# A change to a kernel

A Trainium2 kernel in Tile. Each change is traced through the code before it is run; then its result is given, and at the end why.

## The inputs

From the reference program:

~~~python
D_MODEL = 1024
BATCH = 1
SEQ = 1024
DEPTH = 1
DEC_BATCH = 1
DEC_SEQ = 1024
PAST_LEN = 128
N_MEM = 256
DA_HEADS = 4
DA_DH = D_MODEL // 16
DA_DV = 2 * DA_DH
DA_W = DA_HEADS * DA_DV
CV_W = D_MODEL // 4
CONV_K = 3
MX_HEADS = 4
MX_DH = D_MODEL // 16
MX_W = MX_HEADS * MX_DH
MIX_W = DA_W + CV_W + MX_W
QK_W = 2 * DA_HEADS * DA_DH
SPLITS = (QK_W, QK_W, DA_W, DA_W, CV_W, CV_W, CV_W, CV_W, MX_W, MX_W)
IN_W = sum(SPLITS)
ROPE_THETA = 500000.0
ROT_DIM = DA_DH // 4
Q_BLOCK = 128
ALPHA = (2 * DEPTH) ** 0.25
BETA = (8 * DEPTH) ** -0.25
LN_EPS = 1e-5
kernel_name = "hybrid_diffattn_shortconv_memxattn_encoder"
_first_inputs = setup_inputs
_narrow_inputs = setup_inputs
~~~

The reference program's inputs, by name, type and shape:

~~~text
x_prompt: float32 [1, 1024, 1024]
x_sample: float32 [1, 1024, 1024]
mem_prompt: float32 [1, 256, 1024]
mem_sample: float32 [1, 256, 1024]
in_ln_g: float32 [1024]
in_ln_b: float32 [1024]
w_in: float32 [1, 1024, 3584]
w_mem_kv: float32 [1, 1024, 512]
lam_q1: float32 [1, 64]
lam_k1: float32 [1, 64]
lam_q2: float32 [1, 64]
lam_k2: float32 [1, 64]
subln_g: float32 [1, 128]
conv_w: float32 [1, 3, 256]
w_o: float32 [1, 1024, 1024]
ln_g: float32 [1, 1024]
ln_b: float32 [1, 1024]
~~~

## The kernel

This version passes the check below. Parts that the changes do not touch are left out, as marked.

~~~python
import heapq
import math
from contextlib import ExitStack
import numpy as np
import concourse.bass as bass
import concourse.tile as tile
from concourse import mybir
from concourse.masks import make_identity
from concourse._compat import with_exitstack
F32 = mybir.dt.float32
F32R = mybir.dt.float32r
AF = mybir.ActivationFunctionType
ALU = mybir.AluOpType
AX = mybir.AxisListType
PSUM = bass.MemoryType.PSUM
DRAM = bass.MemoryType.DRAM
P = 128
D = 1024
S = 1024
HS = 512
KB = D // P
H = 4
DH = 64
NMEM = 256
ROT = 16
THETA = 500000.0
ALPHA = 2.0 ** 0.25
EPS = 1e-5
LAM_INIT = 0.8 - 0.6 * math.exp(0.0)
QSCALE = DH ** -0.5
Q0, K0, V0, G0 = 0, 512, 1024, 1536
CB, CC, CH, CG = 2048, 2304, 2560, 2816
QM, GM = 3072, 3328
MKV = 3584
X1, X2, X3 = 3000, 4200, 6200
PD = 1000
TX = (8600, 10600, 14400, 16400, 20500, 22500, 26500, 28500)
TN, TM = 2300, 4500
N0, N1 = 19700, 34000
P2 = 2000
WS = 2500, 5000
W0, W1 = 2500, 1500
LAG = 2200
FD = 800
RD = 2500
MD = 800
XB = 2600
RP = 162000
WP, WP1 = 4500, 9000
PARK, PGAP = (0, 3, 6, 9, 12, 16), 12000
GD = 3500
WD = 2600
SETS = (("Q", 4), ("K", 4), ("V", 4), ("G", 4), ("CB", 2), ("CC", 2), ("CH", 2), ("CG", 2),
        ("QM", 2), ("GM", 2), ("MK", 2), ("MV", 2))
TILE = {}
# ... lines 56 to 58 left out
NT = len(TILE)
SWAP = list(range(8, 16)) + list(range(8)) + list(range(16, 32))
MEMORDER = (0, 2, 1, 3)
def rope_tables():
    inv = (np.float32(THETA) ** (-np.arange(0, ROT, 2, dtype=np.float32) / np.float32(ROT))).astype(np.float32)
    ang = np.arange(S, dtype=np.float32)[:, None] * inv[None, :]
    cos, sin = np.cos(ang).astype(np.float32).T, np.sin(ang).astype(np.float32).T
    out = np.zeros((P, 2, S), np.float32)
    out[:, 0] = 1.0
    for r in (0, DH):
        out[r:r + 8, 0], out[r + 8:r + 16, 0] = cos, cos
        out[r:r + 8, 1], out[r + 8:r + 16, 1] = -sin, sin
    return out
class Flow:
    def __init__(self):
        self.t, self.n, self.due = 0.0, 0, []
    def pe(self, ns):
        self.t += ns
        while self.due and self.due[0][0] <= self.t:
            heapq.heappop(self.due)[2]()
    def after(self, ns, fn):
        done = []
        def once():
            if not done:
                done.append(True)
                fn()
        self.n += 1
        heapq.heappush(self.due, (self.t + ns, self.n, once))
        return once
    def flush(self):
        while self.due:
            self.t = max(self.t, self.due[0][0])
            heapq.heappop(self.due)[2]()
@with_exitstack
def encoder(ctx, tc, x0, x1, xt1, memt, wt, wo, cols, lam4, rope, ln_rows, y0, y1):
    nc = tc.nc
    X, Y = (x0, x1), (y0, y1)
    fl = Flow()
    after = fl.after
    ctx.enter_context(tc.manual_schedule())
    pool = ctx.enter_context(tc.tile_pool(name="sb", bufs=1))
    dram = ctx.enter_context(tc.tile_pool(name="dr", bufs=1, space=DRAM))
    psS = ctx.enter_context(tc.tile_pool(name="psS", bufs=2, space=PSUM))
    psF = ctx.enter_context(tc.tile_pool(name="psF", bufs=1, space=PSUM))
    psX = ctx.enter_context(tc.tile_pool(name="psX", bufs=1, space=PSUM))
    psO = ctx.enter_context(tc.tile_pool(name="psO", bufs=1, space=PSUM))
    BUFS = dict(wraw=2, wh=2, wl=2, kh=2, kl=2, qh=3, ql=3, vh=2, vl=2, e0=8, ev=5, gt=2, og=2, r0=4, small=16)
    def sb(shape, dt, tag, name):
        return pool.tile(shape, dt, tag=tag, name=name, bufs=BUFS.get(tag, 1))
    def bank(shape, name):
        return psX.tile(shape, F32, tag="x", name=name)
    dma = nc.sync.dma_start
    V, G, A, T = nc.vector, nc.gpsimd, nc.scalar, nc.tensor
    def hi_of(out, x, scale=1.0):
        G.tensor_scalar(out, x, scale, 1.0, op0=ALU.mult, op1=ALU.mult)
    def lo_of(out, x, hi, eng=None):
        (eng or V).tensor_tensor(out, x, hi.bitcast(F32), op=ALU.subtract)
    def flat(t, offset, ap):
        return bass.AP(tensor=t.tensor, offset=t.offset + offset, ap=ap)
    const = {}
    def constants():
        ident = const["ident"] = pool.tile([P, P], F32, name="ident")
        make_identity(nc, ident)
        ones = const["ones"] = pool.tile([P, 1], F32, name="ones")
        G.memset(ones, 1.0)
        mhalf = const["mhalf"] = pool.tile([P, 8], F32, name="mhalf")
        G.memset(mhalf, -0.5)
        ccol = const["ccol"] = pool.tile([P, 32], F32, name="ccol")
        dma(ccol, cols)
        lamt = const["lamt"] = sb([P, 4, DH], F32, "gt", "lamt")
        dma(lamt, flat(lam4, 0, [[0, P], [DH, 4], [1, DH]]))
        const["rope"] = sb([P, 2, S], F32, "rope", "ropet")
    def small_constants():
        ccol, lamt = const["ccol"], const["lamt"]
        gain = const["gain"] = pool.tile([P, 1], F32, name="gain")
        V.tensor_scalar(gain, ccol[:, 22:23], 0.5 * (1.0 - LAM_INIT), None, op0=ALU.mult)
        cwh = const["cwh"] = pool.tile([P, 2, 3], F32, name="cwh")
# ... lines 136 to 139 left out
        ls = pool.tile([P, 2], F32, name="ls")
        V.reduce_sum(ls, lpr, axis=AX.X)
        le = pool.tile([P, 2], F32, name="le")
        lam = pool.tile([P, 1], F32, name="lam")
        lamneg = const["lamneg"] = pool.tile([P, 1], F32, name="lamneg")
        def close():
            V.tensor_scalar(lam, le[:, 0:1], le[:, 1:2], LAM_INIT, op0=ALU.subtract, op1=ALU.add)
            V.tensor_scalar(lamneg, lam, -1.0, None, op0=ALU.mult)
        after(3000, lambda: A.activation(le, ls, AF.Exp))
        after(6000, close)
    def dt_(shape, name):
        return dram.tile(shape, F32, name=name)
# ... lines 152 to 159 left out
    r_d = [dt_([S, D], f"res{g}") for g in range(2)]
    h_d = [dt_([KB, 2, P, HS], f"h{i}") for i in range(2)]
    stats = [pool.tile([P, 2, 8], F32, name=f"st{g}") for g in range(2)]
    hT, W = {}, {}
    def new_hT(half):
        for k in range(KB):
            for n in "hl":
                hT[n, k, half] = sb([P, HS], F32R, f"{n}{k}_{half}", f"hT{n}{k}_{half}")
    def row_stats(g, t, xt):
        st = stats[g]
        bs = sb([P, 2, 6], F32, "small", "bs")
# ... lines 171 to 177 left out
        def finish():
            G.tensor_tensor(st[:, 1, t:t + 1], nm[:, 1:2], const["mhalf"][:, 0:1], op=ALU.pow)
            G.tensor_tensor(st[:, 0, t:t + 1], nm[:, 0:1], st[:, 1, t:t + 1], op=ALU.mult)
        after(PD, finish)
    xs = []
    def load_x(t):
        xs.append(sb([P, D], F32, ("kh", "kh", "kl", "kl", "cy", "th", "vh", "vl")[t], "x"))
        dma(xs[t], X[0][t * P:(t + 1) * P, :])
    def norm_tile(t):
        st = stats[0]
        A.activation(xs[t], xs[t], AF.Identity, bias=st[:, 0, t:t + 1], scale=st[:, 1, t:t + 1])
    def norm_transpose(half, kb):
        gcol, bcol = const["ccol"][:, 0:8], const["ccol"][:, 8:16]
        pt = psS.tile([P, S], F32, tag="s", name="pt")[:, 0:HS]
        for i in range(4):
            T.transpose(pt[:, i * P:(i + 1) * P], xs[4 * half + i][:, kb * P:(kb + 1) * P], const["ident"])
        hf = sb([P, HS], F32, "ev", "hf")
        A.activation(hf, pt, AF.Identity, bias=bcol[:, kb:kb + 1], scale=gcol[:, kb:kb + 1])
        hi_of(hT["h", kb, half], hf)
        lo_of(hT["l", kb, half], hf, hT["h", kb, half])
        fl.pe(440)
    def keep_stats():
        def turn():
            pw = bank([16, P], "pst")
            T.transpose(pw, stats[1].rearrange("p i t -> p (i t)"), const["ident"])
            rw = sb([16, P], F32, "ev", "strw")
            A.activation(rw, pw, AF.Copy)
            fl.pe(110)
            after(800, lambda: dma(st_d.rearrange("i (t c) -> (i t) c", c=P), rw))
        extra.append((fl.t, turn))
    def stats_step(t):
        x = sb([P, D], F32, "cu" if t % 2 else "cy", "xs")
        dma(x, X[1][t * P:(t + 1) * P, :])
        def run():
            row_stats(1, t, x)
            if t == 7:
                after(3000, keep_stats)
        after(5000, run)
    def park_rows(half, kb):
        gcol, bcol = const["ccol"][:, 0:8], const["ccol"][:, 8:16]
        c = slice(half * HS, half * HS + HS)
        if kb == 0:
            rowsh[half] = sb([P, 2, HS], F32, "vm", "strow")
            dma(rowsh[half], flat(st_d, half * HS, [[0, P], [S, 2], [1, HS]]))
        rows, tag = rowsh[half], ("kmh", "kml")[kb % 2]
        x = sb([P, HS], F32, "ev", "xt")
        dma(x, xt1[kb * P:(kb + 1) * P, c])
        gk, bk = gcol[:, kb:kb + 1], bcol[:, kb:kb + 1]
        shift = sb([P, HS], F32, tag, "shift")
        def begin():
            A.activation(shift, rows[:, 0], AF.Identity, bias=bk, scale=gk)
            V.scalar_tensor_tensor(x, x, gk, rows[:, 1], op0=ALU.mult, op1=ALU.mult)
        def close():
            G.tensor_tensor(x, x, shift, op=ALU.add)
            hi = sb([P, HS], F32R, tag, "hhi")
            hi_of(hi, x)
            def low():
                V.tensor_tensor(x, x, hi.bitcast(F32), op=ALU.subtract)
                after(2000, lambda: dma(h_d[half][kb, 0], hi.bitcast(F32)))
                after(2000, lambda: dma(h_d[half][kb, 1], x))
            after(X3 - X2, low)
        after(X1, begin)
        after(X2, close)
    rowsh = {}
    def fetch_rows(half, gap):
        new_hT(half)
        def step(kb):
            for i, n in enumerate("hl"):
                dma(hT[n, kb, half].bitcast(F32), h_d[half][kb, i])
        for kb in range(KB):
            after(kb * gap, lambda kb=kb: step(kb))
    raws, split, parked, sets = {}, {}, {}, [0]
    def weights_load(key, c=slice(0, D)):
# ... lines 251 to 262 left out
            raws[key] = sb([P, D], F32, "wraw", "wraw")
        elif c.start == 0:
            return
        dma(raws[key][:, c], wt[TILE[key]][:, c])
    def weights_split(key, eng=None, parts=1):
        if key not in split:
            weights_load(key)
# ... lines 270 to 294 left out
                def park():
                    for d, t in zip(pd, (wh, wl)):
                        dma(d, t.bitcast(F32))
                    parked[key] = pd
                after(WP1 if fillers.i < n_first else WP, park)
    class Fillers:
        def __init__(self, items):
            self.items = items
            self.i = self.k = self.bank = 0
            self.tiles = [(it[0], it[1]) if it[0] not in ("do", "out", "pair") else None for it in items]
        def done(self):
            return self.i >= len(self.items)
        def deep(self):
            return until[7] <= self.i < until[9]
        def ahead(self, i):
            out = []
            for key in self.tiles[i:]:
                if key is not None and (not out or out[-1] != key):
                    out.append(key)
                if len(out) == 3:
                    break
            return out
        def step(self):
            while not self.done() and self.items[self.i][0] == "do":
                self.items[self.i][1]()
                self.i += 1
            if self.done():
                return False
            name, j, g, half = self.items[self.i]
            if name == "pair":
                pairs[j].step(self.k // 4, self.k % 4)
                self.k += 1
                if self.k == 28:
                    self.i += 1
                    self.k = 0
                return True
            if name == "out":
                outs[j].passes(half, self.k)
                self.k += 1
                if self.k == KB:
                    self.i += 1
                    self.k = 0
                return True
            key = (name, j)
            if self.k == 0:
                keys = self.ahead(self.i)
                for old in [o for o in split if o not in (keys if self.deep() else keys[:2])]:
                    del split[old]
                weights_split(key)
                self.keys = keys
                self.ps = self.next_bank(f"p{name}")
            wh, wl = split[key]
            kb, ps = self.k, self.ps
            k = slice(kb * P, (kb + 1) * P)
            if name in ("MK", "MV"):
                hh, hl = memh[kb][:, 0], memh[kb][:, 1]
            else:
                hh, hl = hT["h", kb, half], hT["l", kb, half]
            T.matmul(ps, wh[:, k], hh, start=kb == 0, stop=False)
            T.matmul(ps, wh[:, k], hl, start=False, stop=False)
            T.matmul(ps, wl[:, k], hh, start=False, stop=kb == KB - 1)
            self.k += 1
            if self.k == 1:
                if self.i == 3:
                    after(2600, lambda key=self.keys[1]: weights_split(key))
                elif len(self.keys) > 1:
                    weights_split(self.keys[1], None if self.tiles[self.i] == self.tiles[self.i - 1] or self.i < n_first else V)
                if len(self.keys) > 2 and (self.keys[2] not in parked or self.deep()):
                    load = lambda key=self.keys[2]: weights_load(key)
                    load() if self.i < n_first else after(WD, load)
            if self.k == KB:
                self.i += 1
                self.k = 0
                EVAC[name](ps, j, g, half)
            fl.pe(650)
            return True
        def next_bank(self, name):
            self.bank ^= 1
            return psF.tile([P, HS], F32, tag=f"f{self.bank}", name=name)
        def left(self):
            return sum(KB for it in self.items[self.i:] if it[0] != "do") - self.k
    def store(dst, src, ns=1500):
        after(ns, lambda: dma(dst, src))
    QT, KT = {}, {}
    def rotated(ps, half, scale, outs):
# ... lines 380 to 384 left out
        hi, lo = outs
        def join():
            G.tensor_tensor(sw, sw, r[:, 1, c], op=ALU.mult)
            G.tensor_tensor(t, t, sw, op=ALU.add)
            after(RD, lambda: A.activation(hi, t, AF.Copy, scale=scale))
            after(RD + 1000, lambda: V.scalar_tensor_tensor(
                lo, t, scale, hi.bitcast(F32), op0=ALU.mult, op1=ALU.subtract))
        after(1500, join)
    def evac_q(ps, j, g, half):
        QT[g, j, half] = [sb([P, HS], F32R, tag, tag) for tag in ("qh", "ql")]
        rotated(ps, half, QSCALE, QT[g, j, half])
    def evac_k(ps, j, g, half):
        if (g, j) not in KT:
            KT[g, j] = [sb([P, S], F32R, tag, tag) for tag in ("kh", "kl")]
        rotated(ps, half, 1.0, [t[:, half * HS:half * HS + HS] for t in KT[g, j]])
    vhl = {}
    def evac_v(ps, j, g, half):
# ... lines 402 to 406 left out
        def turn():
            pt = bank([P, 4, P], "pvt")
            for i in range(4):
                T.transpose(pt[:, i, :], s[:, i * P:(i + 1) * P], const["ident"])
            vt = sb([P, 4, P], F32, "ev", "vt")
            A.activation(vt, pt, AF.Copy)
            after(1500, lambda: hi_of(vh, vt))
            after(3000, lambda: lo_of(vl, vt, vh))
            fl.pe(440)
        extra.append((fl.t + 3000, turn))
    def silu2(out, ps):
        th = sb([P, HS], F32, "ev", "tanh")
        A.activation(th, ps, AF.Tanh, scale=0.5)
        V.scalar_tensor_tensor(out, th, 1.0, ps, op0=ALU.add, op1=ALU.mult)
    def evac_gate(dst):
        def go(ps, j, g, half):
            s = sb([P, HS], F32, "ev", "gs")
            silu2(s, ps)
            store(dst[g][j, :, half * HS:half * HS + HS], s, 2500)
        return go
    def evac_qm(ps, j, g, half):
        if j:
            hi, lo = [sb([P, HS], F32R, tag, tag) for tag in ("qh", "ql")]
        else:
            if half == 0:
                cv["qm"] = [sb([P, S], F32R, tag, tag) for tag in ("kh", "kl")]
            hi, lo = [t[:, half * HS:half * HS + HS] for t in cv["qm"]]
        QT[g, "m", j, half] = hi, lo
        t = sb([P, HS], F32, "ev", "qms")
        A.activation(t, ps, AF.Copy, scale=QSCALE)
        after(1500, lambda: hi_of(hi, t))
        after(3000, lambda: lo_of(lo, t, hi))
    cv = {}
    def evac_cc(ps, j, g, half):
        s = sb([P, HS], F32, "ev", "ccs")
        A.activation(s, ps, AF.Copy)
        cv["c", half] = s
    def evac_ch(ps, j, g, half):
# ... lines 445 to 450 left out
        if half == 1:
# ... lines 452 to 454 left out
            for k in (1, 2):
                for i in range(2):
                    c = slice(i * HS, i * HS + HS)
                    after(1500 * (2 * k + i), lambda c=c, k=k: V.scalar_tensor_tensor(
                        y[:, c], u[:, k + c.start:k + c.stop], cwh[:, j, k:k + 1], y[:, c], op0=ALU.mult, op1=ALU.add))
    def evac_cb(ps, j, g, half):
        y = cv["y"][:, half * HS:half * HS + HS]
        V.tensor_tensor(y, ps, y, op=ALU.mult)
    def evac_cg(ps, j, g, half):
        s2 = sb([P, HS], F32, "ev", "s2")
        silu2(s2, ps)
        y = cv["y"]
        def join():
            G.tensor_tensor(s2, s2, y[:, half * HS:half * HS + HS], op=ALU.mult)
            store(mix_d[g][half][4 + j], s2, 2000)
        after(2000, join)
    memh, mraw = [], []
    def load_mem(kb):
        if kb % 2 == 0:
            mraw.append(sb([P, 2, HS], F32, ("th", "tl", "cu", "e1")[kb // 2], "mraw"))
        raw = mraw[kb // 2][:, kb % 2]
        dma(raw, memt[kb])
        memh.append([sb([P, 2, HS], F32R, "e0", "memh"), raw])
    def split_mem(kb):
        t, raw = memh[kb]
        A.activation(t[:, 0], raw, AF.Copy)
        lo_of(t[:, 1], raw, t[:, 0])
        memh[kb] = t
    def evac_mk(ps, j, g, half):
        s = sb([P, HS], F32, "ev", "mks")
        A.activation(s, ps, AF.Copy)
        store(km_d[j], s)
    def evac_mv(ps, j, g, half):
        s = sb([P, HS], F32, "ev", "mvs")
        A.activation(s, ps, AF.Copy)
        def turn():
            pt = bank([P, 4, P], "pmt")
            for i in range(4):
                T.transpose(pt[:, i, :], s[:, i * P:(i + 1) * P], const["ident"])
            o = sb([P, 4, P], F32, "ev", "mvo")
            A.activation(o, pt, AF.Copy)
            fl.pe(440)
            store(vm_d.rearrange("t p c -> p t c")[:, :, j * P:(j + 1) * P], o)
        extra.append((fl.t + 2000, turn))
    EVAC = dict(Q=evac_q, K=evac_k, V=evac_v, G=evac_gate(g_d), CB=evac_cb, CC=evac_cc, CH=evac_ch,
                CG=evac_cg, QM=evac_qm, GM=evac_gate(gm_d), MK=evac_mk, MV=evac_mv)
    extra, busy = [], [0.0]
    def run_extra():
        while extra:
            due = min(extra, key=lambda x: x[0])
            if due[0] > fl.t or busy[0] > fl.t:
                return
            extra.remove(due)
            due[1]()
            busy[0] = fl.t + XB
    class Job:
        def __init__(self, g, h, half):
            self.g, self.h, self.half = g, h, half
            self.mem = h is None
            self.tiles, self.late = [], []
        def load_memory(self):
            g = self.g
            self.kraw = sb([P, 2, NMEM], F32, "ev", "kmraw")
            dma(self.kraw, km_d.rearrange("j p c -> p j c")[:, :, g * NMEM:(g + 1) * NMEM])
            self.vraw = sb([P, 2, NMEM], F32, "ev", "vmraw")
            dma(self.vraw, vm_d[2 * g:2 * g + 2].rearrange("t p c -> p t c"))
        def split_memory(self):
            kh, kl = sb([P, 2, NMEM], F32R, "kmh", "kmh"), sb([P, 2, NMEM], F32R, "kml", "kml")
            A.activation(kh, self.kraw, AF.Copy)
            v = sb([P, 8, 2, DH], F32R, "vm", "vmst")
            raw = self.vraw.rearrange("p t (h d) -> p (t h) d", d=DH)
            hi_of(v[:, :, 0, :], raw)
            def low():
                lo_of(kl, self.kraw, kh)
                lo_of(v[:, :, 1, :], raw, v[:, :, 0, :])
            after(LAG, low)
            self.k = kh, kl
            self.v = v
        def load_gates(self):
            self.gt = []
            for p in range(2 if self.mem else 1):
                gt = sb([P, HS], F32, "gt", "gt")
                src = gm_d[self.g][p] if self.mem else g_d[self.g][self.h]
                dma(gt, src[:, self.half * HS:self.half * HS + HS])
                self.gt.append(gt)
        def score(self, qt):
# ... lines 541 to 543 left out
            ps = [psS.tile([P, S], F32, tag="s", name="ps") for c in range(2)]
# ... lines 545 to 560 left out
            def combine():
                st = sb([P, 1], F32, "small", "ssum")
                V.reciprocal(r, sm)
                V.tensor_scalar(st, sm[:, 0:1], r[:, 1:2], const["lamneg"], op0=ALU.mult, op1=ALU.mult)
                V.tensor_copy(self.r0[:, qt:qt + 1], r[:, 0:1])
                V.scalar_tensor_tensor(e[0], e[1], st, e[0], op0=ALU.mult, op1=ALU.add)
            self.late.append(after(4500, combine))
            self.tiles.append(e[0])
            fl.pe(1400)
        def score_mem(self, qt):
            ps = psS.tile([P, S], F32, tag="s", name="ps")
# ... lines 572 to 587 left out
            def norm(h):
                if h == 0:
                    V.reciprocal(r, sm)
                s = slice(h * NMEM, (h + 1) * NMEM)
                G.tensor_scalar(e[:, s], e[:, s], r[:, h:h + 1], 1.0, op0=ALU.mult, op1=ALU.mult)
# ... lines 593 to 596 left out
        def turn(self, s):
# ... lines 598 to 600 left out
            pt = psS.tile([P, S], F32, tag="s", name="pt")
# ... lines 602 to 607 left out
            def halves():
                A.activation(th, pt, AF.Copy)
                self.t = th, tl, after(1800, lambda: lo_of(tl, pt, th))
            self.t = th, tl, after(400, halves)
            fl.pe(880)
        def av(self, s):
# ... lines 614 to 618 left out
            if s == 0 or self.mem:
                self.po = psO.tile([P, HS], F32, tag="o", name="po")
            for u in range(2):
# ... lines 622 to 626 left out
                else:
                    k, end = 2 * s + u, s == 3 and u == 1
                    vh, vl = vhl[self.g, self.h]
                    T.matmul(self.po, vh[:, k, :], th[:, c], start=k == 0, stop=False)
# ... lines 631 to 637 left out
        def end_mem(self, h):
            po, p, r0 = self.po, h // 2, (h % 2) * DH
            if h % 2 == 0:
                self.og = sb([P, HS], F32, "og", "ogm")
            og = self.og
            A.activation(og[r0:r0 + DH, :], po[DH:P, :], AF.Copy)
            V.tensor_tensor(og[r0:r0 + DH, :], po[0:DH, :], og[r0:r0 + DH, :], op=ALU.add)
            if h % 2 == 1:
                gt = self.gt[p]
                V.scalar_tensor_tensor(og, og, 0.5, gt, op0=ALU.mult, op1=ALU.mult)
                store(mix_d[self.g][self.half][6 + p], og)
        def end_head(self):
            po = self.po
            self.sq = sb([P, HS], F32, "sq", "sq")
            A.activation(self.sq, po, AF.Square)
            self.og = sb([P, HS], F32, "og", "og")
            V.scalar_tensor_tensor(self.og, po, const["gain"], self.gt[0], op0=ALU.mult, op1=ALU.mult)
            extra.append((fl.t + 5000, self.rms))
        def rms(self):
            pr = bank([P, 4], "pr")
            for i in range(4):
                T.matmul(pr[:, i:i + 1], self.sq[:, i * P:(i + 1) * P], const["ones"], start=True, stop=True)
# ... lines 660 to 662 left out
            G.tensor_tensor(ms, ms, r0, op=ALU.mult)
            G.tensor_scalar(ms, ms, 1.0, EPS, op0=ALU.mult, op1=ALU.add)
            G.tensor_tensor(ms, ms, const["mhalf"][:, 0:4], op=ALU.pow)
            G.tensor_tensor(rs, ms, r0, op=ALU.mult)
            g, h, half, og = self.g, self.h, self.half, self.og
            rd = dram.tile([4, P], F32, name=f"rd{g}_{h}_{half}")
            def rows():
                pw = bank([4, P], "pw")
                T.transpose(pw, rs, const["ident"])
                rw = sb([4, P], F32, "sq", "rw")
# ... lines 673 to 676 left out
                def spread():
                    self.rb = sb([P, HS], F32, "sq", "rb")
                    dma(self.rb, flat(rd, 0, [[0, P], [1, HS]]))
                def fin():
                    G.tensor_tensor(og, og, self.rb, op=ALU.mult)
                    store(mix_d[g][half][h], og)
                after(13500, fin)
            extra.append((fl.t + 6000, rows))
            fl.pe(100)
    def job_steps(job, prev, prev2, nxt):
        out = []
        memory = nxt and nxt.mem and not job.mem
        for s in range(4):
            if not job.mem:
                out.append([lambda s=s: job.score(s)])
            else:
                out.append([lambda i=i: job.score(i) for i in (s, s + 1)] if s % 2 == 0 else [])
            if s == 0 and prev2:
                out[-1].append(lambda: prev2.av(3))
            if s and prev:
                out[-1].append(lambda s=s: prev.av(s - 1))
            if prev and s == (0 if prev.mem else 1):
                out[-1].append(lambda: after(GD, prev.load_gates))
            out += [[], [lambda s=s: prev.turn(s)] if prev else [], [], [], []]
            if s == 1 and memory:
                out[-1].append(nxt.load_memory)
            out.append([])
            if s == 2 and memory:
                out[-1].append(nxt.split_memory)
            if s == 3 and nxt and nxt.mem and job.mem:
                out[-1].append(lambda: (setattr(nxt, "k", job.k), setattr(nxt, "v", job.v)))
        return out
    def run(steps, until):
        total = fillers.left() - sum(KB for it in fillers.items[until:] if it[0] != "do")
        done = 0
        for n, step in enumerate(steps):
            for fn in step:
                fn()
            while done < total * (n + 1) // len(steps):
                fillers.step()
                done += 1
                run_extra()
    def park_unit(n, x, dst):
        hi = sb([P, HS], F32R, ("kmh", "kml")[n % 2], "whi")
        hi_of(hi, x)
        after(1500, lambda: V.tensor_tensor(x, x, hi.bitcast(F32), op=ALU.subtract))
        def out():
            dma(dst[0], hi.bitcast(F32))
            dma(dst[1], x)
        after(3800, out)
    def park_wo(r):
        def block(t, kb, n):
            dma(t, wo[kb * P:(kb + 1) * P, n * HS:(n + 1) * HS])
            return t
        def new():
            return sb([P, HS], F32, "ev", "wob")
        xx = sb([P, 2, HS], F32, "vm", "wox")
        b11, b12 = block(xx[:, 0], r, 0), block(xx[:, 1], r, 1)
        def sums():
            yy, t2 = sb([P, 2, HS], F32, "wraw", "woy"), new()
            b22, b21 = block(yy[:, 0], r + 4, 1), block(yy[:, 1], r + 4, 0)
            def go():
                V.tensor_tensor(b22, b22, b12, op=ALU.subtract)
                G.tensor_tensor(b12, b12, b11, op=ALU.subtract)
                V.tensor_tensor(t2, b22, b11, op=ALU.add)
                V.tensor_tensor(b21, b21, t2, op=ALU.subtract)
                for i, (x, dst) in enumerate(((b22, wt_d[2, r]), (t2, wt_d[1, r]), (b21, wt_d[3, r]),
                                              (b12, wt_d[0, r]), (b11, wo_d[r, 0]))):
                    after(1500 + 2200 * i, lambda i=i, x=x, dst=dst: park_unit(i, x, dst))
            after(5000, go)
        after(1000, sums)
        for i, (kb, n) in enumerate(((r, 1), (r + 4, 0), (r + 4, 1))):
            def alone(i=i, kb=kb, n=n):
                x = block(new(), kb, n)
                after(4000, lambda: park_unit(i + 1, x, wo_d[kb, n]))
            after(21000 + 3500 * i, alone)
    resid = {}
    def park_residual(i):
        if i == 0:
            ag = resid["g"] = sb([P, D], F32, "vm", "ag")
            dma(ag, flat(ln_rows, 0, [[0, P], [1, D]]))
            resid["b"] = [sb([P, HS], F32, ("kmh", "kml")[n], "ab") for n in range(2)]
            for n in range(2):
                dma(resid["b"][n], flat(ln_rows, D + n * HS, [[0, P], [1, HS]]))
            def scale():
                for r in (ag, *resid["b"]):
                    G.tensor_scalar(r, r, ALPHA, 1.0, op0=ALU.mult, op1=ALU.mult)
            after(3500, scale)
        g, t = i // 8, i % 8
        x = sb([P, D], F32, "wraw", "xres")
        dma(x, X[g][t * P:(t + 1) * P, :])
        st = stats[g]
        after(4000, lambda: A.activation(x, x, AF.Identity, bias=st[:, 0, t:t + 1], scale=st[:, 1, t:t + 1]))
        after(5500, lambda: V.tensor_tensor(x, x, resid["g"], op=ALU.mult))
        for n in range(2):
            c = slice(n * HS, n * HS + HS)
            after(7000, lambda n=n, c=c: G.tensor_tensor(x[:, c], x[:, c], resid["b"][n], op=ALU.add))
        after(10500, lambda: dma(r_d[g][t * P:(t + 1) * P, :], x))
    def load_wo(n, gap):
        def step(kb):
            W[kb, n] = [sb([P, HS], F32R, f"{s}{kb}_{n}", f"wo{s}{kb}_{n}") for s in "hl"]
            for t, src in zip(W[kb, n], wo_d[kb, n]):
                dma(t.bitcast(F32), src)
        for kb in range(KB):
            after(kb * gap, lambda kb=kb: step(kb))
    def load_sums(i, tags):
        ts = [[sb([P, 2, HS], F32R, tag, "wot") for j in range(2)] for tag in tags]
        for j in range(2):
            for s in range(2):
                dma(ts[s][j].bitcast(F32), wt_d[i, 2 * j:2 * j + 2, s].rearrange("r p c -> p r c"))
        W["T", i] = [[ts[s][r // 2][:, r % 2] for s in range(2)] for r in range(4)]
    def load_rows():
        for name, tag, i in (("lg", "qh", 2), ("lb", "ql", 3)):
            W[name] = [sb([P, HS], F32, tag, name) for n in range(2)]
            for n in range(2):
                dma(W[name][n], flat(ln_rows, i * D + n * HS, [[0, P], [1, HS]]))
    def load_mix(g, t, tag):
        mr = sb([P, KB, P], F32, tag, "mraw")
        dma(mr, mix_d[g][t // 4].rearrange("k p c -> p k c")[:, :, (t % 4) * P:(t % 4 + 1) * P])
        return mr
    def residuals(g, p):
        i = (4 * g + p) % 3
        if i == 0:
            both = sb([P, 2, D], F32, "rope", "xr")
            xs = [both[:, 0], both[:, 1]]
        else:
            xs = [sb([P, D], F32, tag, "xr") for tag in (("cu", "cy"), ("e1", "vm"))[i - 1]]
        for j, x in enumerate(xs):
            dma(x, r_d[g][(2 * p + j) * P:(2 * p + j + 1) * P, :])
        return xs
    def stat_of(y, n, bs):
        if n == 0 and bs[0] is None:
            bs[0] = sb([P, 2, 6], F32, "small", "bso")
        V.bn_stats(bs[0][:, n, :], y[:, n * HS:n * HS + HS])
    def normalise(g, t, y, bs, mixed):
        mv = sb([P, 2], F32, "small", "mvo")
        V.bn_aggr(mv, bs)
        ve = sb([P, 1], F32, "small", "veo")
        G.tensor_scalar(ve, mv[:, 1:2], 1.0, EPS, op0=ALU.mult, op1=ALU.add)
        G.tensor_tensor(ve, ve, const["mhalf"][:, 0:1], op=ALU.pow)
        halves = [slice(n * HS, n * HS + HS) for n in range(2)]
        def out(c):
            dst = Y[g][t * P:(t + 1) * P, c]
            if g == 0 and t < 4:
                store(dst, y[:, c], 3000)
            else:
                A.dma_start(dst, y[:, c])
        def centre(n, c):
            V.scalar_tensor_tensor(y[:, c], y[:, c], mv[:, 0:1], W["lg"][n], op0=ALU.subtract, op1=ALU.mult)
        def scale(n, c):
            V.scalar_tensor_tensor(y[:, c], y[:, c], ve, W["lb"][n], op0=ALU.mult, op1=ALU.add)
            out(c)
        def close(n, c):
            G.tensor_tensor(y[:, c], y[:, c], W["lb"][n], op=ALU.add)
            after(2000, lambda: out(c))
        if not mixed:
            for n, c in enumerate(halves):
                after(FD * n, lambda n=n, c=c: centre(n, c))
                after(FD * (2 + n), lambda n=n, c=c: scale(n, c))
            return
        nb = sb([P, 1], F32, "small", "nbo")
        G.tensor_tensor(nb, mv[:, 0:1], ve, op=ALU.mult)
        G.tensor_scalar(nb, nb, -1.0, 1.0, op0=ALU.mult, op1=ALU.mult)
        after(1500, lambda: A.activation(y, y, AF.Identity, bias=nb, scale=ve))
        for n, c in enumerate(halves):
            after(2800 + FD * n, lambda n=n, c=c: V.tensor_tensor(y[:, c], y[:, c], W["lg"][n], op=ALU.mult))
            after(4000 + 1700 * n, lambda n=n, c=c: close(n, c))
    class Out:
        def __init__(self, g, t):
            self.g, self.t = g, t
            self.bs = [None]
        def load(self):
            self.mr = load_mix(self.g, self.t, "wraw")
        def residual(self):
            xs = residuals(self.g, self.t // 2)
            outs[self.t].xt, outs[self.t + 1].xt = xs
        def prepare(self):
            tags = ("wh", "wl") if self.t == 1 else ("vh", "vl")
            self.mh = sb([P, KB, P], F32R, tags[0], "mixh")
            A.activation(self.mh, self.mr, AF.Copy)
            self.ml = sb([P, KB, P], F32R, tags[1], "mixl")
            self.late = after(1500, lambda: lo_of(self.ml, self.mr, self.mh))
        def passes(self, n, kb):
# ... lines 860 to 863 left out
            for ti, (a, b) in enumerate(((self.mh, wh), (self.mh, wl), (self.ml, wh))):
                T.matmul(self.ps, a[:, kb, :], b, start=kb == 0 and ti == 0, stop=kb == KB - 1 and ti == 2)
            if kb == KB - 1:
                c = slice(n * HS, n * HS + HS)
                V.tensor_tensor(self.xt[:, c], self.ps, self.xt[:, c], op=ALU.add)
                stat_of(self.xt, n, self.bs)
                if n == 1:
                    normalise(self.g, self.t, self.xt, self.bs[0], False)
            fl.pe(650)
    class Pair:
        ORDER = (("A", 0, 0, None), ("S12", 1, 1, 1), ("A", 1, 0, None), ("S12", 0, 2, 0), ("S34", 0, 3, 2), ("S34", 1, 2, None),
                 ("A22", 0, 3, 3))
        def __init__(self, g, p):
            self.g, self.p = g, p
            self.bs = [None], [None]
            self.ops = {}
        def load(self):
            self.mr = [load_mix(self.g, 2 * self.p + j, ("wh", "wl")[j]).rearrange("p k c -> p (k c)") for j in range(2)]
            self.x = residuals(self.g, self.p)
        def sums(self):
            lo, hi = slice(0, HS), slice(HS, D)
            m1, m2 = self.mr
            self.s = [sb([P, HS], F32, tag, "sums") for tag in ("gt", "gt", "og", "og")]
            s1, s2, s3, s4 = self.s
            G.tensor_tensor(s1, m2[:, lo], m2[:, hi], op=ALU.add)
            G.tensor_tensor(s2, s1, m1[:, lo], op=ALU.subtract)
            def rest():
                G.tensor_tensor(s3, m1[:, lo], m2[:, lo], op=ALU.subtract)
                G.tensor_tensor(s4, m1[:, hi], s2, op=ALU.subtract)
            self.rest = after(4000, rest)
        def splits(self, name):
            if name == "A":
                hi, lo = sb([P, D], F32R, "wh", "ah"), sb([P, D], F32R, "wl", "al")
                parts = [(slice(0, D), self.mr[0])]
            elif name == "A22":
                hi, lo = sb([P, HS], F32R, "kmh", "a2h"), sb([P, HS], F32R, "kml", "a2l")
                parts = [(slice(0, HS), self.mr[1][:, HS:])]
            else:
                tags = ("wraw", "wraw") if name == "S12" else ("th", "tl")
                hi, lo = [sb([P, D], F32R, tag, "sh") for tag in tags]
                if name == "S34":
                    self.rest()
                i = 0 if name == "S12" else 2
                parts = [(slice(j * HS, j * HS + HS), self.s[i + j]) for j in range(2)]
            for c, x in parts:
                A.activation(hi[:, c], x, AF.Copy)
                lo_of(lo[:, c], x, hi[:, c])
            self.ops[name] = hi, lo
        def step(self, i, kk):
            nxt = self.nxt
            name, half, bank_, ti = self.ORDER[i]
            if kk == 0:
                if i == 0:
                    self.f = [fillers.next_bank("pa"), fillers.next_bank("pb")]
                if i == 3:
                    s = psS.tile([P, S], F32, tag="s", name="pcd")
                    self.f += [s[:, 0:HS], s[:, HS:S]]
                if i == 1 and nxt:
                    nxt.load()
            ps = self.f[bank_]
            b = W["T", ti][kk] if ti is not None else W[((0, 0), None, (4, 0), None, None, (4, 1))[i][0] + kk, (0, 0, 0, 0, 0, 1)[i]]
            ah, al = [t[:, half * HS + kk * P:half * HS + (kk + 1) * P] for t in self.ops[name]]
            first = i in (0, 1, 3, 4) and kk == 0
            for n, (x, y) in enumerate(((ah, b[0]), (ah, b[1]), (al, b[0]))):
                T.matmul(ps, x, y, start=first and n == 0, stop=kk == 3 and n == 2, skip_group_check=i in (2, 5, 6))
            fl.pe(650)
            if kk == 3:
                self.after_product(i)
        def after_product(self, i):
            nxt, f, (x1, x2) = self.nxt, self.f, self.x
            lo, hi = slice(0, HS), slice(HS, D)
            if i == 0:
                self.s1 = sb([P, HS], F32, "ev", "s1")
                A.activation(self.s1, f[0], AF.Copy)
            if i == 1:
                self.u = sb([P, HS], F32, "ev", "u")
                V.tensor_tensor(self.u, f[1], self.s1, op=ALU.add)
                G.tensor_tensor(x1[:, hi], x1[:, hi], self.u, op=ALU.add)
                G.tensor_tensor(x2[:, lo], x2[:, lo], self.u, op=ALU.add)
            if i == 2:
                V.tensor_tensor(x1[:, lo], f[0], x1[:, lo], op=ALU.add)
                stat_of(x1, 0, self.bs[0])
                if nxt:
                    nxt.sums()
                    nxt.splits("A")
            if i == 3:
                self.s5 = sb([P, HS], F32, "ev", "s5")
                A.activation(self.s5, f[2], AF.Copy)
                G.tensor_tensor(x2[:, hi], x2[:, hi], self.s5, op=ALU.add)
                if nxt:
                    nxt.splits("S12")
            if i == 4:
                w = sb([P, HS], F32, "ev", "w7")
                V.tensor_tensor(w, f[3], self.u, op=ALU.add)
                V.tensor_tensor(x2[:, hi], x2[:, hi], w, op=ALU.add)
            if i == 5:
                V.tensor_tensor(x1[:, hi], f[2], x1[:, hi], op=ALU.add)
                stat_of(x1, 1, self.bs[0])
                normalise(self.g, 2 * self.p, x1, self.bs[0][0], False)
            if i == 6:
                V.tensor_tensor(x2[:, lo], f[3], x2[:, lo], op=ALU.add)
                stat_of(x2, 0, self.bs[1])
                stat_of(x2, 1, self.bs[1])
                normalise(self.g, 2 * self.p + 1, x2, self.bs[1][0], nxt is not None)
                if nxt:
                    nxt.splits("S34")
                    nxt.splits("A22")
    def items(g, names, halves):
        return [(n.rstrip("0123456789"), int(n.lstrip("BCGHKMQV") or 0), g, half)
                for n in names.split() for half in halves]
    both, last, ends = (0, 1), "G3 QM0 QM1 GM0 GM1", "GM0 GM1 CB1 CG1"
    plan = [
        [(0, "V0 G0", (1,)), (0, "K1", both)], [(0, "Q1 V1 CC0", both)], [(0, "G1 CH0 CB0", both)],
        [(0, "CG0 Q2 K2 V2", both)], [(0, "G2 CC1 CH1", both)], [(0, "CB1 Q3 K3 V3", both)],
        [(0, "CG1", both), (0, last, (0,))], [(0, last, (1,))],
# ... lines 979 to 992 left out
    pairs = [Pair(0, 2), Pair(0, 3)] + [Pair(1, p) for p in range(4)]
    for p, q in zip(pairs, pairs[1:] + [None]):
        p.nxt = q
    def start_out():
        outs[0].load()
        outs[1].load()
        outs[0].residual()
        after(4000, outs[0].prepare)
    def do(fn, ns=0):
        return ("do", (lambda: after(ns, fn)) if ns else fn)
    tail = []
    def tail_done():
        assert tail, "the sums' buffers are not free yet"
    n_last = len(its) - 1
    its[n_last + 1:] = [do(outs[1].prepare), do(lambda: load_wo(1, W1)), do(lambda: load_sums(2, ("kh", "kl")))]
    its[n_last - 1:n_last - 1] = [do(start_out, 1500)]
    until[-1] = len(its)
    its += [do(outs[2].load), ("out", 0, 0, 0), do(outs[2].prepare, P2), do(outs[2].residual), ("out", 1, 0, 0), do(load_rows),
            ("out", 2, 0, 0), ("out", 0, 0, 1), do(outs[3].load), ("out", 1, 0, 1), do(outs[3].prepare), do(pairs[0].load),
            ("out", 2, 0, 1), do(tail_done), ("out", 3, 0, 0), do(lambda: load_sums(1, ("e0", "e0"))), do(lambda: load_sums(0, ("e0", "e0"))),
            do(pairs[0].sums), do(lambda: pairs[0].splits("A"), 3000), do(lambda: pairs[0].splits("S12"), 4500),
            do(lambda: pairs[0].splits("S34"), 6000), do(lambda: pairs[0].splits("A22"), 7000),
            ("out", 3, 0, 1), do(lambda: load_sums(3, ("vh", "vl")))]
    its += [("pair", i, 0, 0) for i in range(len(pairs))]
    fillers = Fillers(its)
    early = []
    jobs = [Job(g, h, half) for g in range(2) for h in (0, 1, 2, 3, None) for half in range(2)]
    a, b = slice(0, HS), slice(HS, D)
    weights_load(("MK", 0), a)
# ... lines 1022 to 1043 left out
        after(TX[t], lambda t=t: row_stats(0, t, xs[t]))
# ... lines 1045 to 1051 left out
    while fillers.i < n_first:
        fillers.step()
        run_extra()
        while early and early[0][0] <= fl.t:
            early.pop(0)[1]()
    prev = prev2 = None
    for n, job in enumerate(jobs):
        if n == 19:
            load_wo(0, W0)
        if n < 2:
            for i in range(4):
                after(1000 + 8000 * i, lambda t=4 * n + i: stats_step(t))
        if n in (7, 8):
            fetch_rows(n - 7, 2500)
        if n == 11:
            for r in range(4):
                after(6000 + 38000 * r, lambda r=r: park_wo(r))
            for i in range(16):
                after(RP + 6000 * i, lambda i=i: park_residual(i))
        if 2 <= n <= 6:
            for i in range(PARK[n - 2], PARK[n - 1]):
                after(1500 + PGAP * (i - PARK[n - 2]), lambda i=i: park_rows(i // KB, i % KB))
        run(job_steps(job, prev, prev2, jobs[n + 1] if n + 1 < len(jobs) else None), until[n])
        prev, prev2 = job, prev
    for s in range(4):
        prev.av(s - 1) if s else prev2.av(3)
        if s == 0:
            after(GD, prev.load_gates)
        for k in range(2):
            fillers.step()
            run_extra()
# ... lines 1083 to 1091 left out
def kernel(x_prompt, x_sample, mem_prompt, mem_sample, in_ln_g, in_ln_b, w_in, w_mem_kv,
# ... lines 1093 to 1095 left out
    def a(v):
        return np.asarray(v)
# ... lines 1098 to 1113 left out
    args = [nc.dram_tensor(n, v.shape, mybir.dt.from_np(v.dtype), kind="ExternalInput").ap() for n, v in arrays.items()]
    args += [nc.dram_tensor(f"out_{i}", (S, D), F32, kind="ExternalOutput").ap() for i in range(2)]
    with tile.TileContext(nc) as tc:
        encoder(tc, *args)
    r = run_bass_kernel_spmd(nc, [arrays], core_ids=[0])
    return tuple(r.results[0][f"out_{i}"].reshape(1, S, D) for i in range(2))
~~~

## The check

Each version is built for the chip and then run in the instruction-level simulator with its race detector on. The run must end, and the outputs must be finite and agree with the reference within bounds. A version can fail by a data race, a semaphore race, a deadlock, NaN or inf, wrong values, a read of memory that it has not written, or a refusal by the build. The simulator fills memory that was never written with NaN and refuses most reads of bytes that still belong to an earlier tile. Tile gives a tile its slot at its first write; tiles of one tag take their slots in the order in which the code first writes them, while other ready work may be reordered; a deadlock over slots is found when the kernel is built. The race detector takes semaphore waits and drains, with what follows from them, as order. Queue order serves between TensorE's matmuls and transposes, except in the row-tile case below; on another engine it does not order a compute instruction's write after an earlier compute instruction's read, whatever the distance. It also counts as data races, when nothing orders them, two engines on one PSUM bank and 32-partition quadrant, reads included; two matmuls from different row tiles of one tiling mode into one bank and quadrant; and two Pool instructions in which different Q7 cores both read or both write the same 16 partitions, the cores being counted from each operand's start partition. A wait on an engine's compute instruction covers its earlier compute instructions. Most reads of SBUF or PSUM bytes last written under another tensor's name are refused, padding included.

## Change 1, to the kernel above

~~~diff
--- before.py
+++ after.py
@@ -719,7 +719,7 @@
     def park_unit(n, x, dst):
         hi = sb([P, HS], F32R, ("kmh", "kml")[n % 2], "whi")
         hi_of(hi, x)
-        after(1500, lambda: V.tensor_tensor(x, x, hi.bitcast(F32), op=ALU.subtract))
+        after(300, lambda: G.tensor_tensor(x, x, hi.bitcast(F32), op=ALU.subtract))
         def out():
             dma(dst[0], hi.bitcast(F32))
             dma(dst[1], x)
@@ -736,20 +736,20 @@
             yy, t2 = sb([P, 2, HS], F32, "wraw", "woy"), new()
             b22, b21 = block(yy[:, 0], r + 4, 1), block(yy[:, 1], r + 4, 0)
             def go():
-                V.tensor_tensor(b22, b22, b12, op=ALU.subtract)
+                G.tensor_tensor(b22, b22, b12, op=ALU.subtract)
                 G.tensor_tensor(b12, b12, b11, op=ALU.subtract)
-                V.tensor_tensor(t2, b22, b11, op=ALU.add)
-                V.tensor_tensor(b21, b21, t2, op=ALU.subtract)
+                G.tensor_tensor(t2, b22, b11, op=ALU.add)
+                G.tensor_tensor(b21, b21, t2, op=ALU.subtract)
                 for i, (x, dst) in enumerate(((b22, wt_d[2, r]), (t2, wt_d[1, r]), (b21, wt_d[3, r]),
                                               (b12, wt_d[0, r]), (b11, wo_d[r, 0]))):
-                    after(1500 + 2200 * i, lambda i=i, x=x, dst=dst: park_unit(i, x, dst))
+                    after(4500 + 2600 * i, lambda i=i, x=x, dst=dst: park_unit(i, x, dst))
             after(5000, go)
         after(1000, sums)
         for i, (kb, n) in enumerate(((r, 1), (r + 4, 0), (r + 4, 1))):
             def alone(i=i, kb=kb, n=n):
                 x = block(new(), kb, n)
                 after(4000, lambda: park_unit(i + 1, x, wo_d[kb, n]))
-            after(21000 + 3500 * i, alone)
+            after(19500 + 4000 * i, alone)
     resid = {}
     def park_residual(i):
         if i == 0:
@@ -767,11 +767,11 @@
         dma(x, X[g][t * P:(t + 1) * P, :])
         st = stats[g]
         after(4000, lambda: A.activation(x, x, AF.Identity, bias=st[:, 0, t:t + 1], scale=st[:, 1, t:t + 1]))
-        after(5500, lambda: V.tensor_tensor(x, x, resid["g"], op=ALU.mult))
+        after(6500, lambda: V.tensor_tensor(x, x, resid["g"], op=ALU.mult))
         for n in range(2):
             c = slice(n * HS, n * HS + HS)
-            after(7000, lambda n=n, c=c: G.tensor_tensor(x[:, c], x[:, c], resid["b"][n], op=ALU.add))
-        after(10500, lambda: dma(r_d[g][t * P:(t + 1) * P, :], x))
+            after(8500, lambda n=n, c=c: G.tensor_tensor(x[:, c], x[:, c], resid["b"][n], op=ALU.add))
+        after(11800, lambda: dma(r_d[g][t * P:(t + 1) * P, :], x))
     def load_wo(n, gap):
         def step(kb):
             W[kb, n] = [sb([P, HS], F32R, f"{s}{kb}_{n}", f"wo{s}{kb}_{n}") for s in "hl"]
@@ -805,7 +805,7 @@
             dma(x, r_d[g][(2 * p + j) * P:(2 * p + j + 1) * P, :])
         return xs
     def stat_of(y, n, bs):
-        if n == 0 and bs[0] is None:
+        if bs[0] is None:
             bs[0] = sb([P, 2, 6], F32, "small", "bso")
         V.bn_stats(bs[0][:, n, :], y[:, n * HS:n * HS + HS])
     def normalise(g, t, y, bs, mixed):
@@ -916,8 +916,7 @@
                 if i == 0:
                     self.f = [fillers.next_bank("pa"), fillers.next_bank("pb")]
                 if i == 3:
-                    s = psS.tile([P, S], F32, tag="s", name="pcd")
-                    self.f += [s[:, 0:HS], s[:, HS:S]]
+                    self.f += [bank([P, HS], "pc"), psO.tile([P, HS], F32, tag="o", name="pd")]
                 if i == 1 and nxt:
                     nxt.load()
             ps = self.f[bank_]
@@ -943,19 +942,20 @@
             if i == 2:
                 V.tensor_tensor(x1[:, lo], f[0], x1[:, lo], op=ALU.add)
                 stat_of(x1, 0, self.bs[0])
-                if nxt:
-                    nxt.sums()
-                    nxt.splits("A")
             if i == 3:
                 self.s5 = sb([P, HS], F32, "ev", "s5")
                 A.activation(self.s5, f[2], AF.Copy)
                 G.tensor_tensor(x2[:, hi], x2[:, hi], self.s5, op=ALU.add)
                 if nxt:
-                    nxt.splits("S12")
+                    nxt.sums()
+                    nxt.splits("A")
             if i == 4:
                 w = sb([P, HS], F32, "ev", "w7")
                 V.tensor_tensor(w, f[3], self.u, op=ALU.add)
                 V.tensor_tensor(x2[:, hi], x2[:, hi], w, op=ALU.add)
+                stat_of(x2, 1, self.bs[1])
+                if nxt:
+                    after(1500, lambda: nxt.splits("S12"))
             if i == 5:
                 V.tensor_tensor(x1[:, hi], f[2], x1[:, hi], op=ALU.add)
                 stat_of(x1, 1, self.bs[0])
@@ -963,7 +963,6 @@
             if i == 6:
                 V.tensor_tensor(x2[:, lo], f[3], x2[:, lo], op=ALU.add)
                 stat_of(x2, 0, self.bs[1])
-                stat_of(x2, 1, self.bs[1])
                 normalise(self.g, 2 * self.p + 1, x2, self.bs[1][0], nxt is not None)
                 if nxt:
                     nxt.splits("S34")
~~~

### Trace

1. Hunks, in order.
 - `park_unit`: the subtract `x - hi` moves from V to G, delay 1500 to 300. Tags `kmh`/`kml`, plus x in `ev`, `vm` or `wraw`.
 - `park_wo`: three V ops move to G. Units start at 4500 + 2600*i (was 1500 + 2200*i); `alone` starts at 19500 + 4000*i (was 21000 + 3500*i).
 - `park_residual`: the V multiply goes 5500 to 6500, the G adds 7000 to 8500, the store 10500 to 11800. Tag `wraw`.
 - `stat_of`: the tile is made whichever half comes first. Tag `small`.
 - `Pair.step`: `f[2]`, `f[3]` become the psX `x` bank and the psO `o` bank, instead of a two-bank psS tile.
 - `after_product`: `nxt.sums()` and `splits("A")` move from product 2 to 3, and `splits("S12")` from 3 to 4 plus 1500. The statistics of x2's half 1 move from product 6 to 4.

2. Are the new G operands legal? x, `b22`, `b12`, `b11`, `t2`, `b21` and `hi` are SBUF fp32 tiles (`hi` through `bitcast(F32)`), all starting at partition 0 with 128 partitions. The Trainium skill's PSUM page bars GpSimd from PSUM only, and none is there. Each Q7 core keeps its own 16 partitions. `t2` is written by G before its unit reads it. The subtract follows `hi_of`, and the values are unchanged. Closed.

3. Order in `go`: b22 -= b12 reads the old b12; then b12 -= b11; t2 = b22 + b11; b21 -= t2. This is the same order as before, now all on G. Closed by the text order.

4. `park_unit` tags `kmh`/`kml` have one buffer each. Nominal times from the start T of `park_wo`: `sums` 1000, `go` 6000, units 10500, 13100, 15700, 18300, 20900, stores 3800 later. Units 0 and 2 are 5200 apart, more than 3800. Unit 3 (`kml`) stores at 22100; `alone` 0 calls `park_unit(1)` (`kml`) at 23500. The margin is 1400, less the drift of nested `after` calls. An inversion here would put a G write before a sync DMA in code order, on different queues. The DMA needs only earlier G work, so this alone is no proven cycle. It stays a possibility.

5. `park_residual`. `BUFS` gives `wraw=2`. Call i does `x = sb([P, D], F32, "wraw", "xres")` and `dma(x, X[g]...)`, the load on `nc.sync`. Its last reader is `after(11800, lambda: dma(r_d[g]..., x))`, also `nc.sync`. The calls are armed at n == 11 by `after(RP + 6000 * i, ...)`, all from one base B. Load i+2 needs the slot of x(i), since x(i+1) holds the other. Its nominal due time is B + RP + 6000*i + 12000.

6. When is the store of x(i) due? `Flow.pe` does `self.t += ns` first and then pops everything due. An `after` inside a popped call counts from the new `self.t`, not from the due time. With d_i as the lateness of call i, the store is due at B + RP + 6000*i + d_i + 11800. The heap pops by due time, so load i+2 comes first whenever d_i > 200. Steps are 650 for a filler, 880 for a turn, 1400 for a score. Lateness is spread over 0 to 650 or more, so above 200 in roughly two calls of three.

7. By hand, with RP + B as zero. i=0: if the step that crosses 0 ends at 400, the store of x(0) is due at 12200, load 2 at 12000. A step reaching 12350 pops both, load first; a step ending at 12100 pops only the load. In both cases `dma(x(2))` precedes `dma(r_d, x(0))` on the sync queue. A middle trip, i=6 with lateness 300: store at 36000 + 12100 = 48100, load 8 at 48000, inverted again. Last pair, i=13 against 15: the same 200 margin. With 14 such pairs, an inversion somewhere is nearly certain. A pair escapes only with d_i at most 200.

8. Did the earlier version have it? The store was due at 10500 + d_i; with d_i at most about 1400 it is due by 11900, before 12000. Both order by heap key, so the store always came first. The change removes exactly that margin.

9. Does the inversion stop the machine? Load i+2 is the first write of its tile and takes its slot then. The slot is released only after all accessors of x(i), the store among them. The store sits behind the load on the same in-order sync queue, under `tc.manual_schedule()`. The load waits for the store and the store for the load. Could `wraw` have a third free slot? `BUFS` says 2, and `sb` passes it. Could the store be issued by another engine? `dma = nc.sync.dma_start`, so no. This is a slot cycle, found at build.

10. `stat_of` and the early x2 statistics: x2[hi] gets `s5` (product 3) and `w` (product 4), and product 6 touches only lo. The half is final when read. `small` has 16 buffers and only a few are taken in between. Closed.

11. Banks: 2*2 (psS) + 2 (psF) + 1 + 1 = 8, unchanged, each new tile being 2 KiB. f[2] is started at product 3 and extended at 5; f[3] started at 4 and extended at 6. Readers are A at 3, V at 4, 5, 6. The next pair reaches product 3 after them. The last job is a memory job, which adds no extra turn for bank `x`. Closed on the printed lines; `passes` is partly left out.

12. Pair operands: `nxt.splits("S12")` fires 1500 after product 4, inside product 5 (4 * 650 = 2600), so before `nxt.step(1, 0)`. The `wraw` slots of the old S12 were last read at product 3. `nxt.sums()` at 3 precedes it. `rest` is forced by `splits("S34")` through the `once` wrapper. Closed.

13. Weighing: legality, values, banks and pair order hold. The residual parking inverts load and store on one queue with two slots, almost surely for some i. The forecast is a deadlock over the `wraw` slots when the kernel is built; the remaining doubt is whether the builder moves the ready store ahead of the blocked load.

Verdict before the run: it deadlocks (chance of passing: 21 in 100).

### Result

The version deadlocked.

~~~text
DeadlockException: Deadlock detected!
Tile xres_7703 (needed by I-7704, InstDMACopy from kernel.py::767) is waiting for a slot of tag 'wraw' of pool 'sb' (bufs=2); all of that tag's slots are held by xres_7582, xres_7638.
Tile ps_7845 (needed by I-7847, InstMatmult from kernel.py::551) is waiting for a slot of tag 's' of pool 'psS' (bufs=2); all of that tag's slots are held by ps_7844, pt_7783.
If the tiles on a line above must be live at the same time, raise bufs= for their tag or give some of them another tag.
  line 1115, in kernel: with tile.TileContext(nc) as tc:
~~~

## Trying a fix

Steps 5 to 9 found this fault. Line 767 is the residual load: xres_7703 waits on `wraw`, whose two slots xres_7582 and xres_7638 hold. The store at 11800 set it off. The repair must put it back before load i+2; the stalled ps_7845 is a separate line.

~~~diff
--- before.py
+++ after.py
@@ -772,5 +772,5 @@
             c = slice(n * HS, n * HS + HS)
             after(8500, lambda n=n, c=c: G.tensor_tensor(x[:, c], x[:, c], resid["b"][n], op=ALU.add))
-        after(11800, lambda: dma(r_d[g][t * P:(t + 1) * P, :], x))
+        after(10500, lambda: dma(r_d[g][t * P:(t + 1) * P, :], x))
     def load_wo(n, gap):
         def step(kb):
~~~

At 10500 the store keeps the 1500 margin of the passing version, and it still follows the adds at 8500 in code order. The message names a residual tile, armed after all four `park_wo` calls, so their thinner `kml` margin seems harmless. The hidden risk is in the pairs: new banks for `f[2]` and `f[3]` and later operand splits, which the deadlock kept from running. The traced order there holds, so a pass is likely. Chance of passing: 84 in 100.

The patched version passed the check.

The run confirms that with the store back at 10500 the build finds no slot deadlock and the checks pass; the patched version was not run on a chip. It cures the fault. It gives up the store's move to 11800, so only 2000 separate the adds from the store instead of 3300. Whether the thinner `kml` margin is ever inverted stays open; spacing `alone` later would widen it.

## Why change 1 failed

The deciding rule joins the check's statement that a tile takes its slot at its first write with the code's heap order: when a load that needs a slot comes first on the sync queue, and the store that frees this slot stands behind it, neither can go.

Before the change, 12000 - 10500 = 1500 protected the pair, more than the largest printed step, `fl.pe(1400)`. The second waiting tile, in `psS`, is likely a consequence, since the repair touched no PSUM line.

On a chip. The build stops while the instructions are being ordered, so no program exists and nothing reaches a chip.

The trace in hindsight. Steps 5 to 9 decided it, and they hold. Recounted: 36000 + 300 + 11800 = 48100 against 48000; 14 pairs; 10500 + 1400 = 11900, below 12000. Step 6's "roughly two calls of three" is an estimate. The doubt in step 13, whether the builder would move the ready store ahead, is settled: it did not. Step 4's possible `kml` inversion, with its nominal margin of 23500 - 22100 = 1400, is still in the patched version, which passed. Step 11 leaned on the left-out part of `passes`; the pass bears out its banks. The message's `psS` line was not foreseen.

To carry over. When a delayed last use of a rotating buffer is moved in a schedule like this `Flow`, compare buffer count times call spacing with the delay plus the largest lateness of the call. If the next load and the freeing store share one queue, an inverted pair can be a slot cycle.
